# A change to a kernel

A Trainium2 kernel in Tile. Each change is traced through the code before it is run; then its result is given, and at the end why.

## The inputs

From the reference program:

~~~python
D_MODEL = 1024
BATCH = 1
SEQ = 1024
DEPTH = 1
MIX_WIDTH = D_MODEL
CONV_WIDTH = MIX_WIDTH // 2
FFT_WIDTH = MIX_WIDTH - CONV_WIDTH
GROUP_DIM = 64
CONV_HEADS = CONV_WIDTH // GROUP_DIM
FFT_GROUPS = FFT_WIDTH // GROUP_DIM
IN_PROJ_WIDTH = 3 * CONV_WIDTH + FFT_WIDTH
CONV_K = 3
MEM_LEN = 256
XATTN_HEADS = 4
XATTN_HEAD_DIM = D_MODEL // XATTN_HEADS
N_EXPERTS = 32
TOP_K = 4
D_EXPERT = D_MODEL
SWIGLU_LIMIT = 7.0
SWIGLU_ALPHA = 1.702
ROW_BLOCK = 128
EPS = 1e-5
kernel_name = "hymba_conv_fnet_xmem_moe_encoder"
_drawn_inputs = setup_inputs
def setup_inputs(seed: int = 0) -> dict:
    key = jax.random.key(seed)
    ks = jax.random.split(key, 24)
    f32 = jnp.float32
    def nrm(k, shape, scale):
        return jax.random.normal(k, shape, f32) * scale
    def gain(k, shape):
        return 1.0 + 0.02 * jax.random.normal(k, shape, f32)
    L = DEPTH
    return {
        "x": nrm(ks[0], (BATCH, SEQ, D_MODEL), 1.0),
        "mem": nrm(ks[1], (BATCH, MEM_LEN, D_MODEL), 1.0),
        "norm_mix": gain(ks[2], (L, D_MODEL)),
        "w_in": nrm(ks[3], (L, D_MODEL, IN_PROJ_WIDTH), D_MODEL ** -0.5),
        "conv_w": nrm(ks[4], (L, CONV_K, CONV_WIDTH), CONV_K ** -0.5),
        "g_conv_out": gain(ks[5], (L, CONV_WIDTH)),
        "g_fft_out": gain(ks[6], (L, FFT_WIDTH)),
        "w_out": nrm(ks[7], (L, MIX_WIDTH, D_MODEL), MIX_WIDTH ** -0.5),
        "norm_xattn": gain(ks[8], (L, D_MODEL)),
        "norm_mem": gain(ks[9], (L, D_MODEL)),
        "w_q": nrm(ks[10], (L, D_MODEL, D_MODEL), D_MODEL ** -0.5),
        "w_k": nrm(ks[11], (L, D_MODEL, D_MODEL), D_MODEL ** -0.5),
        "w_v": nrm(ks[12], (L, D_MODEL, D_MODEL), D_MODEL ** -0.5),
        "w_o": nrm(ks[13], (L, D_MODEL, D_MODEL), D_MODEL ** -0.5),
        "norm_ffn": gain(ks[14], (L, D_MODEL)),
        "w_router": nrm(ks[15], (L, D_MODEL, N_EXPERTS), D_MODEL ** -0.5),
        "b_router": nrm(ks[16], (L, N_EXPERTS), 0.01),
        "w_gate_up": nrm(ks[17], (L, N_EXPERTS, D_MODEL, 2 * D_EXPERT), D_MODEL ** -0.5),
        "b_gate_up": nrm(ks[18], (L, N_EXPERTS, 2 * D_EXPERT), 0.02),
        "w_down": nrm(ks[19], (L, N_EXPERTS, D_EXPERT, D_MODEL), D_EXPERT ** -0.5),
        "b_down": nrm(ks[20], (L, N_EXPERTS, D_MODEL), 0.02),
        "norm_final": gain(ks[21], (D_MODEL,)),
    }
def setup_inputs(seed=0):
    import zlib
    import numpy as np
    out = dict(_drawn_inputs(seed))
    spreads = {}
    factors = {'norm_xattn': 6.783,
     'norm_mem': 4.567,
     'b_gate_up': 20.724,
     'b_down': 23.789,
     'norm_final': 7.56,
     'norm_ffn': 5.135,
     'b_router': 6.892}
    for name, (base, spread) in spreads.items():
        noise = np.random.default_rng([zlib.crc32(name.encode()), seed]).standard_normal(out[name].shape)
        drawn = base * np.exp(spread * noise) if base else spread * noise
        out[name] = __import__('jax').numpy.asarray(drawn.astype(out[name].dtype))
    for name, factor in factors.items():
        out[name] = (out[name] * factor).astype(out[name].dtype)
    return out
~~~

## The kernel

This version passes the check below. Parts that the changes do not touch are left out, as marked.

~~~python
from contextlib import ExitStack
import numpy as np
import concourse.bass as bass
import concourse.tile as tile
from concourse import mybir
from concourse.bass import ds
from concourse._compat import with_exitstack
F32 = mybir.dt.float32
F32R = mybir.dt.float32r
BF16 = mybir.dt.bfloat16
I32 = mybir.dt.int32
U32 = mybir.dt.uint32
AF = mybir.ActivationFunctionType
ALU = mybir.AluOpType
AX = mybir.AxisListType
P = 128
S = 1024
D = 1024
KT = D // P
H2 = 512
HF = 256
NE = 32
ESTR = S + P
EPS = 1e-5
LIMIT = 7.0
ALPHA = 1.702
N64 = 2
N32 = 18
STATIC = NE - 1
EARLY = 6
NBLK = 64
RAWS = 9
HELD = 6
AHEAD = 4
V_GMIX, V_GXA, V_GMEM, V_GFFN, V_GC, V_GF, V_CW = 0, 8, 16, 24, 32, 36, 40
C_ID, C_TRI, C_COS, C_SIN, C_ALT = 0, 128, 256, 384, 512
def rem_rows(r):
    if r < N64 or r == STATIC:
        return 64
    return 32 if r < N32 else 0
def rank_order():
    heavy, light = list(range(N32)), list(range(N32, STATIC))
    n, nl = len(heavy) + len(light), len(light)
    order = [STATIC]
    for i in range(n):
        order.append(light.pop(0) if (i + 1) * nl // n > i * nl // n else heavy.pop(0))
    return order
@with_exitstack
def kernel_body(ctx: ExitStack, tc: tile.TileContext, A, out, dbg=None):
    nc = tc.nc
    PS = bass.MemoryType.PSUM
    cp = ctx.enter_context(tc.tile_pool(name="cp", bufs=1))
    dp = ctx.enter_context(tc.tile_pool(name="dp", bufs=1, space=bass.MemoryType.DRAM))
    mp = ctx.enter_context(tc.tile_pool(name="mp", bufs=1))
    mmp = ctx.enter_context(tc.tile_pool(name="mmp", bufs=4, space=PS))
    tpp = ctx.enter_context(tc.tile_pool(name="tpp", bufs=2, space=PS))
    smp = ctx.enter_context(tc.tile_pool(name="smp", bufs=2, space=PS))
    ordered = ExitStack()
    ordered.enter_context(tc.manual_schedule())
    def mm_bank(name="mm"):
        return mmp.tile([P, H2], F32, name=name, tag="mm")
    def tp_bank(name="tp"):
        return tpp.tile([P, H2], F32, name=name, tag="tp")
    def sm_bank(name="sm"):
        return smp.tile([P, H2], F32, name=name, tag="sm")
    def s8(name, shape, dt=F32):
        return mp.tile(list(shape), dt, name=name, tag="s8", bufs=20)
    def s4(name, shape, dt=F32):
        return mp.tile(list(shape), dt, name=name, tag="s4", bufs=7)
    def t2(name, shape=(P, H2), dt=F32):
        return mp.tile(list(shape), dt, name=name, tag="t2", bufs=6)
    def small(name, shape, dt=F32, bufs=1):
        return mp.tile(list(shape), dt, name=name, bufs=bufs)
    def dump(name, ap):
        if dbg and name in dbg:
            nc.gpsimd.dma_start(out=dbg[name], in_=ap)
    def f(ap):
        return ap.bitcast(F32)
    def rsqrt(dst, v, tmp):
        nc.vector.tensor_scalar(tmp.bitcast(I32), v.bitcast(I32), 1, None, op0=ALU.logical_shift_right)
        nc.vector.tensor_scalar(dst.bitcast(I32), tmp.bitcast(I32), -1.0, float(0x5F3759DF), op0=ALU.mult, op1=ALU.add)
        for _ in range(3):
            nc.vector.scalar_tensor_tensor(tmp, dst, v, dst, op0=ALU.mult, op1=ALU.mult)
            nc.vector.tensor_scalar(tmp, tmp, -0.5, 1.5, op0=ALU.mult, op1=ALU.add)
            nc.vector.tensor_tensor(dst, dst, tmp, op=ALU.mult)
    def split(src, dh, dl, scale=None):
        if scale is None:
            nc.scalar.activation(dh, src, AF.Copy)
            nc.vector.tensor_tensor(dl, src, f(dh), op=ALU.subtract)
        else:
            nc.scalar.activation(dh, src, AF.Copy, scale=scale)
            nc.vector.scalar_tensor_tensor(dl, src, scale, f(dh), op0=ALU.mult, op1=ALU.subtract)
    fill = []
    def mm3(ps, pairs, start=True, stop=True):
        n = len(pairs)
        for i, ((lh, ll), (rh, rl)) in enumerate(pairs):
            nc.tensor.matmul(ps, lh, rh, start=start and i == 0, stop=False)
            nc.tensor.matmul(ps, lh, rl, start=False, stop=False)
            nc.tensor.matmul(ps, ll, rh, start=False, stop=stop and i == n - 1)
            if fill:
                fill.pop(0)()
    def sum_cols(srcs):
        b = sm_bank("colps")
        k = 0
        for src in srcs:
            for j in range(src.shape[-1] // P):
                def one(k=k, s=src[:, j * P:(j + 1) * P]):
                    nc.tensor.matmul(b[:, k:k + 1], s, ones[:, 0:1], start=True, stop=True)
                fill.append(one)
                k += 1
        return b[:, :k]
# ... lines 112 to 124 left out
    def rms_diag(c):
        k = c.shape[-1]
        dg = t2("dg")
        nc.vector.tensor_tensor(dg[:, :k * P].rearrange("p (k t) -> p k t", k=k), ident[:, None, :].to_broadcast([P, k, P]),
                                c[:, :, None].to_broadcast([P, k, P]), op=ALU.mult)
        return dg[:, :k * P]
    def rms_row(dg, dst):
        ps = sm_bank("rowps")[:, :dg.shape[-1]]
        nc.tensor.matmul(ps, ones, dg, start=True, stop=True)
        nc.scalar.activation(dst, ps, AF.Copy)
    def sq_acc(src, acc, first, eng=nc.vector):
        n = src.shape[-1]
        if first:
            nc.scalar.activation(acc, src, AF.Square)
        else:
            q = t2("sq")
            nc.scalar.activation(q[:, :n], src, AF.Square)
            eng.tensor_tensor(acc, acc, q[:, :n], op=ALU.add)
    acc_d = dp.tile([S + P, D], F32, name="acc_d")
    h_d = dp.tile([S + P, D], F32, name="h_d")
    x1_d = dp.tile([2, KT, P, H2], F32, name="x1_d")
    tab_d = dp.tile([NE * ESTR, 2], I32, name="tab_d")
    ov_d = dp.tile([NBLK, 2], I32, name="ov_d")
    hs = [slice(h * H2, (h + 1) * H2) for h in range(2)]
# ... lines 149 to 156 left out
    def load_w(n, pieces=1, between=None):
        while len(raws) < min(n, len(specs)):
            src, kt = specs[len(raws)]
            raw = s4("wraw", [P, kt, S // kt])
            m = kt // pieces
            for q in range(pieces):
                nc.sync.dma_start(out=raw[:, q * m:(q + 1) * m], in_=src[:, q * m:(q + 1) * m])
                if between:
                    between(q)
            raws.append(raw)
    def split_part(raw, t, q, m):
        split(raw[:, q * m:(q + 1) * m], t[0][:, q * m:(q + 1) * m], t[1][:, q * m:(q + 1) * m])
    def new_part(i):
        kt = raws[i].shape[1]
        parts.append((s4("wh", [P, kt, S // kt], F32R), s4("wl", [P, kt, S // kt], F32R)))
        return parts[-1]
    def split_w(n):
        while len(parts) < min(n, len(specs)):
            i = len(parts)
            split_part(raws[i], new_part(i), 0, raws[i].shape[1])
    def next_w(ahead=1):
        i = used[0]
        used[0] += 1
        load_w(i + 2 + ahead)
        split_w(i + 1 + ahead)
        return parts[i]
    vec = cp.tile([P, 52], F32, name="vec")
    nc.scalar.dma_start(out=vec, in_=A["vec"])
    cst = cp.tile([P, 2 * P], F32, name="cst")
    ident = cst[:, C_ID:C_ID + P]
    ones = cp.tile([P, P], F32, name="ones")
    nc.vector.memset(ones, 1.0)
    nc.scalar.activation(ones[:, 0:1], ones[:, 0:1], AF.Copy)
    brt = cp.tile([P, NE], F32, name="brt")
    iot = cp.tile([P, NE], F32, name="iot")
    iote = cp.tile([P, NE], F32, name="iote")
    ioti = cp.tile([P, NE], I32, name="ioti")
    tri = cp.tile([P, P], BF16, name="tri")
    oneb = cp.tile([P, P], BF16, name="oneb")
    msum = cp.tile([P, NE], F32, name="msum")
    msb = cp.tile([P, NE], BF16, name="msb")
    tokid = cp.tile([P, 8], I32, name="tokid")
    eid = cp.tile([64, 8], F32, name="eid")
    jd = cp.tile([P, 2], F32, name="jd")
    def consts():
        nc.scalar.dma_start(out=brt, in_=A["b_router"].partition_broadcast(P))
        nc.scalar.dma_start(out=eid, in_=A["eid"])
        nc.scalar.dma_start(out=jd, in_=A["jd"])
        nc.gpsimd.iota(ioti, pattern=[[1, NE]], base=0, channel_multiplier=0)
        nc.gpsimd.iota(tokid, pattern=[[P, 8]], base=P, channel_multiplier=1)
        nc.vector.tensor_copy(iot, ioti)
        nc.vector.tensor_scalar(iote, iot, float(ESTR), None, op0=ALU.mult)
        nc.vector.tensor_copy(tri, cst[:, C_TRI:C_TRI + P])
        nc.vector.memset(oneb, 1.0)
        nc.vector.memset(msum, 0.0)
        nc.vector.memset(msb, 0.0)
# ... lines 213 to 216 left out
    def xk(h, k):
        return xh[h][k // 4][:, k % 4, :], xl[h][k // 4][:, k % 4, :]
    def load_x(h, g):
        for q in range(4):
            nc.sync.dma_start(out=xraw[h][g][:, q, :], in_=A["xT"][h, g * 4 + q])
    def split_x(h, kk):
        g, k = kk // 4, kk % 4
        split(xraw[h][g][:, k, :], xh[h][g][:, k, :], xl[h][g][:, k, :], scale=vec[:, V_GMIX + kk:V_GMIX + kk + 1])
    def sum_x(h, kk, sx):
        sq_acc(xraw[h][kk // 4][:, kk % 4, :], sx, kk == 0)
    def z_mm(w, h, bank=mm_bank):
        ps = bank()
        mm3(ps, [((w[0][:, k, :], w[1][:, k, :]), xk(h, k)) for k in range(KT)])
        return ps
    uT = [s8(f"uT{h}", [P, 4, H2]) for h in range(2)]
    def u_out(ps, ct, h):
        nc.vector.tensor_tensor(uT[h][:, ct, :], ps, row1[:, h, :], op=ALU.mult)
# ... lines 234 to 247 left out
    pu = [z_mm(w0, 0)]
# ... lines 249 to 278 left out
    AB = []
# ... lines 280 to 309 left out
    def fold_pe(ct):
        if not AB:
            AB.extend([[s8(f"ab{i}{q}", [P, 4, H2], F32R) for q in range(2)] for i in range(2)])
        th, tl = folds[ct][:, :4, :], folds[ct][:, 4:, :]
        for i in range(2):
            ps = mm_bank()
            for j in range(4):
                s = slice((j % 2) * P, (j % 2 + 1) * P)
                mm3(ps[:, j * P:(j + 1) * P], [((th[:, 2 * i + j // 2, s], tl[:, 2 * i + j // 2, s]),
                                                (chd[:, i, 0, :], chd[:, i, 1, :]))])
            split(ps, AB[i][0][:, ct, :], AB[i][1][:, ct, :])
# ... lines 321 to 354 left out
    def nothing():
        pass
    def fold_first():
        for i in range(2):
            split(cs[i], chd[:, i, 0, :], chd[:, i, 1, :])
        fold_dve(0)
    def fold_next(ct):
        def go():
            fold_pe(ct)
            if ct < 3:
                fold_dve(ct + 1)
        return go
    dtab = []
    def dft_tables():
        dtab.extend([s8("dth", [P, 8, HF], F32R), s8("dtl", [P, 8, HF], F32R)])
        for i in range(4):
            raw = t2("dtr")
            nc.sync.dma_start(out=raw, in_=A["dft"][:, i * H2:(i + 1) * H2])
            rv = raw.rearrange("p (a b) -> p a b", a=2)
            split(rv, dtab[0][:, 2 * i:2 * i + 2, :], dtab[1][:, 2 * i:2 * i + 2, :])
# ... lines 375 to 378 left out
    def mem_k(k):
        return mraw[0][:, k, :] if k < 4 else mraw[k // 2 - 1][:, k % 2, :]
    def load_mem():
        mraw.append(s4("memr", [P, 4, HF]))
        nc.sync.dma_start(out=mraw[0], in_=A["memT"][:, 0:4, :])
        for g in range(2):
            mraw.append(t2("memr2", [P, 2, HF]))
            nc.sync.dma_start(out=mraw[1 + g], in_=A["memT"][:, 4 + 2 * g:6 + 2 * g, :])
    mem = {}
    def mem_squares():
        mq = mem["q"] = t2("mq", [P, 2, HF])
        for k in range(KT):
            nc.scalar.activation(mq[:, min(k, 1), :], mem_k(k), AF.Square)
            if k:
                nc.vector.tensor_tensor(mq[:, 0, :], mq[:, 0, :], mq[:, 1, :], op=ALU.add)
    def mem_rms():
        mem["r"] = rms_diag(rms_cols(sum_cols([mem["q"][:, 0, :]]), D))
    def mem_norm():
        mq = mem["q"]
        rms_row(mem["r"], mq[:, 1, :])
        for k in range(KT):
            nc.vector.scalar_tensor_tensor(mem_k(k), mem_k(k), vec[:, V_GMEM + k:V_GMEM + k + 1], mq[:, 1, :],
                                           op0=ALU.mult, op1=ALU.mult)
# ... lines 402 to 405 left out
    def seq_mm(ct):
        sb = []
        for i in range(2):
            ps = mm_bank()
            for j in range(2):
                mm3(ps[:, j * HF:(j + 1) * HF],
                    [((AB[i][0][:, ct, (2 * j + nt) * P:(2 * j + nt + 1) * P], AB[i][1][:, ct, (2 * j + nt) * P:(2 * j + nt + 1) * P]),
                      (dtab[0][:, (2 * i + j) * 2 + nt, :], dtab[1][:, (2 * i + j) * 2 + nt, :])) for nt in range(2)])
            sb.append(ps)
        return sb
# ... lines 416 to 447 left out
    def mem_mm():
        wh, wl = next_w()
        ps = tp_bank()
        mm3(ps[:, :HF], [((wh[:, k, :], wl[:, k, :]), (mh[:, k, :], ml[:, k, :])) for k in range(KT)])
        return ps
    def mem_out(j, ps):
        if j < KT:
            split(ps[:, :HF], kth[:, j, :], ktl[:, j, :])
        else:
            nc.scalar.activation(vT[:, j - KT, :], ps[:, :HF], AF.Copy)
    sq = {0: sq0[0], 1: sq0[1]}
    ps = {}
# ... lines 460 to 462 left out
        ps[j] = mem_mm()
# ... lines 464 to 501 left out
    def logit_scale():
        rs = rms_cols(sum_cols(row4), D, 256.0)
        nrs = small("nrs", [P, 8])
        nc.vector.tensor_scalar(nrs, rs, -1.0, None, op0=ALU.mult)
        sc.extend([rs, nrs])
    pT, late = [], []
    def flush():
        while late:
            late.pop(0)()
# ... lines 511 to 513 left out
        for hh in range(2):
# ... lines 515 to 527 left out
        st = small("st", [P, 8], bufs=4)
# ... lines 529 to 550 left out
            def back(pr=pr, h=h, tsl=tsl):
                if pt[h] is None:
                    pt[h] = (s8(f"pth{hp}{h}", [P, 4, H2], F32R), s8(f"ptl{hp}{h}", [P, 4, H2], F32R))
                tb = tp_bank()
                for j in range(4):
                    nc.tensor.transpose(tb[:, j * P:(j + 1) * P], pr[:, j * P:(j + 1) * P], ident)
                split(tb.rearrange("p (a b) -> p a b", a=4), pt[h][0][:, :, tsl], pt[h][1][:, :, tsl])
# ... lines 558 to 560 left out
    def split_v(t):
        if t == 5:
            vt.extend([s8("vth", [P, KT, HF], F32R), s8("vtl", [P, KT, HF], F32R)])
        if t >= 5 and t < 7:
            s = slice((t - 5) * 4, (t - 4) * 4)
            split(vT[:, s, :], vt[0][:, s, :], vt[1][:, s, :])
    M = scores_matrix(0)
    logit_scale()
    scores(0, M, lambda t: None)
    M = scores_matrix(1)
    scores(1, M, split_v)
    VW = []
# ... lines 573 to 594 left out
    gff = s4("gff", [P, D])
# ... lines 596 to 603 left out
    tiles = [dict() for _ in range(8)]
    BT = []
    def tile_a(t, x2, c0):
        T = tiles[t]
        tsl = slice(t * P - c0, t * P - c0 + P)
        T["xt"] = s4("xt", [P, D])
        T["ht"] = s4("ht", [P, D])
        T["lp"] = sm_bank("lgps")
        for q in range(2):
            tb = tp_bank()
            for j in range(4):
                nc.tensor.transpose(tb[:, j * P:(j + 1) * P], x2(q * 4 + j)[:, tsl], ident)
            nc.scalar.activation(T["xt"][:, q * H2:(q + 1) * H2], tb, AF.Copy)
        for k in range(KT):
            nc.tensor.matmul(T["lp"][:, :NE], x2(k)[:, tsl], wr[:, k, :], start=k == 0, stop=k == KT - 1)
        T["r3"] = small("r3", [P, 4], bufs=2)
        nc.scalar.activation(T["ht"], T["xt"], AF.Square, accum_out=T["r3"][:, 0:1])
    def tile_b(t):
        T = tiles[t]
        r3 = T["r3"]
        nc.vector.tensor_scalar(r3[:, 0:1], r3[:, 0:1], 1.0 / D, EPS, op0=ALU.mult, op1=ALU.add)
        rsqrt(r3[:, 1:2], r3[:, 0:1], r3[:, 2:3])
        lg = small("lg", [P, NE], bufs=2)
        nc.vector.scalar_tensor_tensor(lg, T["lp"][:, :NE], r3[:, 1:2], brt, op0=ALU.mult, op1=ALU.add)
        nc.gpsimd.tensor_scalar(T["ht"], T["xt"], r3[:, 1:2], None, op0=ALU.mult)
        nc.gpsimd.tensor_tensor(T["ht"], T["ht"], gff, op=ALU.mult)
        nc.scalar.dma_start(out=h_d[(t + 1) * P:(t + 2) * P, :], in_=T["ht"])
        w = T["w"] = small("rt", [P, 32], bufs=2)
        ix = small("rix", [P, 8], U32, bufs=2)
        nc.vector.max(out=w[:, 0:8], in_=lg)
        nc.vector.max_index(out=ix, in_max=w[:, 0:8], in_values=lg)
        nc.vector.tensor_scalar(w[:, 8:9], w[:, 0:1], -1.0, None, op0=ALU.mult)
        nc.scalar.activation(w[:, 9:13], w[:, 0:4], AF.Exp, bias=w[:, 8:9], accum_out=w[:, 13:14])
        nc.vector.tensor_copy(w[:, 16:20], ix[:, 0:4])
        oh = T["oh"] = mp.tile([P, 4, NE], F32, name="oh", tag="oh", bufs=3)
        nc.vector.tensor_tensor(oh, iot[:, None, :].to_broadcast([P, 4, NE]),
                                w[:, 16:20, None].to_broadcast([P, 4, NE]), op=ALU.is_equal)
        mk = T["mk"] = small("mk", [P, NE], bufs=2)
        nc.vector.tensor_reduce(mk, oh.rearrange("p k e -> p e k"), axis=AX.X, op=ALU.add)
        T["mkb"] = small("mkb", [P, NE], BF16, bufs=2)
        nc.vector.tensor_copy(T["mkb"], mk)
        nc.vector.reciprocal(w[:, 14:15], w[:, 13:14])
        nc.vector.tensor_scalar(w[:, 24:28], w[:, 9:13], w[:, 14:15], None, op0=ALU.mult)
        ow = mp.tile([P, 4, NE], F32, name="ow", tag="oh", bufs=3)
        nc.vector.tensor_tensor(ow, oh, w[:, 24:28, None].to_broadcast([P, 4, NE]), op=ALU.mult)
        T["wd"] = small("wd", [P, NE], bufs=2)
        nc.vector.tensor_reduce(T["wd"], ow.rearrange("p k e -> p e k"), axis=AX.X, op=ALU.add)
    def tile_c(t):
        T = tiles[t]
        ps = T["ps"] = sm_bank("posps")
        nc.tensor.matmul(ps[:, :NE], tri, T["mkb"], start=True, stop=False)
        nc.tensor.matmul(ps[:, :NE], oneb, msb, start=False, stop=True)
        nc.tensor.transpose(ps[:NE, HF:HF + P], T["wd"], ident)
        T["wdT"] = t2("wdT", [NE, P])
        nc.scalar.activation(T["wdT"], ps[:NE, HF:HF + P], AF.Copy)
    def tile_d(t):
        T = tiles[t]
        w, oh = T["w"], T["oh"]
        nc.vector.tensor_tensor(msum, msum, T["mk"], op=ALU.add)
        nc.vector.tensor_copy(msb, msum)
        sb = small("sb", [P, NE], bufs=2)
        nc.vector.tensor_tensor(sb, T["ps"][:, :NE], iote, op=ALU.add)
        nc.vector.tensor_tensor(oh, oh, sb[:, None, :].to_broadcast([P, 4, NE]), op=ALU.mult)
        nc.vector.tensor_reduce(w[:, 20:24], oh, axis=AX.X, op=ALU.add)
        sl = small("slot", [P, 4], I32, bufs=4)
        nc.vector.tensor_copy(sl, w[:, 20:24])
        pl = small("pl", [P, 4, 2], I32, bufs=4)
        nc.vector.tensor_copy(pl[:, :, 0], tokid[:, t:t + 1].to_broadcast([P, 4]))
        nc.vector.tensor_copy(f(pl[:, :, 1]), w[:, 24:28])
        spacer = small("spacer", [1, 4])
        for k in range(4):
            i = nc.gpsimd.indirect_dma_start(out=tab_d[:, :], out_offset=bass.IndirectOffsetOnAxis(ap=sl[:, k:k + 1], axis=0),
                                             in_=pl[:, k, :], in_offset=None)
            for o in scat:
                tc.declare_no_dep(i.ins, o.ins, reason="slots are distinct")
            scat.append(i)
            nc.gpsimd.memset(spacer, 0.0)
    def tile_e(t):
        T = tiles[t]
        for c in range(2):
            ps = mm_bank("bd")
            nc.tensor.matmul(ps, T["wdT"], bdn[:, hs[c]], start=True, stop=True)
            nc.vector.tensor_tensor(T["xt"][:, hs[c]], ps, T["xt"][:, hs[c]], op=ALU.add)
        nc.scalar.dma_start(out=acc_d[(t + 1) * P:(t + 2) * P, :], in_=T["xt"])
    order = rank_order()
    ready, ex = [False, False], []
    st = [None] * NE
    ch = {}
    nload, nsplit = [0], [0]
    dead = [0]
    def prologue(i):
        r = order[i]
        m = rem_rows(r)
        e = 0 if r == STATIC else nc.sync.value_load(ordr[0:1, r:r + 1], min_val=0, max_val=NE - 1)
        s = st[i] = dict(r=r, m=m, G=128 // m if m else 0, src=A["w_exp"][ds(e, 1)].rearrange("o j p f -> (o j) p f"), e=e)
        if r != STATIC:
            tables(i)
            if m:
                rem_tables(i)
    def gather(dst, src, idx, m):
        nc.gpsimd.indirect_dma_start(out=dst[:m], out_offset=None, in_=src[:, :],
                                     in_offset=bass.IndirectOffsetOnAxis(ap=idx[:m, 0:1], axis=0))
    def scatter_add(dst, idx, src):
        nc.gpsimd.indirect_dma_start(out=dst, out_offset=bass.IndirectOffsetOnAxis(ap=idx, axis=0),
                                     in_=src, in_offset=None, compute_op=ALU.add)
    def tables(i):
        s = st[i]
        s["idx"] = small("idx", [P, 2], I32, bufs=3)
        nc.sync.dma_start(out=s["idx"], in_=tab_d[ds(s["e"] * ESTR, P), :])
        s["xg"] = s4("xg", [P, D])
        gather(s["xg"], h_d if i else h_d[:(EARLY + 1) * P], s["idx"], P)
    def rem_tables(i):
        s = st[i]
        m, G = s["m"], s["G"]
        idr = s["idr"] = small("idr", [P, 2], I32, bufs=2)
        for g in range(G):
            nc.sync.dma_start(out=idr[g * m:(g + 1) * m], in_=tab_d[ds(s["e"] * ESTR + P, m), :])
        s["xgr"] = s4("xgr", [P, D])
        gather(s["xgr"], h_d, idr, m)
    def load_more():
        while nload[0] < NE * 12 and nload[0] - dead[0] < RAWS:
            q = nload[0]
            if q == NE * 12 - 12 + HELD and not ready[1]:
                return
            i, j = q // 12, q % 12
            if j == 0:
                if i and not ready[0]:
                    return
                prologue(i)
            raw = s8("raw", [P, 4, H2])
            nc.sync.dma_start(out=raw, in_=st[i]["src"][j].rearrange("p (k f) -> p k f", k=4))
            ch[q] = [raw, None, None]
            nload[0] += 1
    def split_to(n):
        while nsplit[0] < min(n, nload[0]):
            q = nsplit[0]
            c = ch[q]
            c[1], c[2] = s8("eh", [P, 4, H2], F32R), s8("el", [P, 4, H2], F32R)
            split(c[0], c[1], c[2])
            nsplit[0] += 1
            if not st[q // 12]["m"]:
                dead[0] += 1
    def glu(hdst, pg, pu, n, m):
        g, sg, u = t2("g"), t2("sg"), t2("u")
        nc.vector.tensor_scalar(g[:m, :n], pg, LIMIT, None, op0=ALU.min)
        nc.scalar.activation(sg[:m, :n], g[:m, :n], AF.Sigmoid, scale=ALPHA)
        nc.vector.tensor_scalar(u[:m, :n], pu, LIMIT, -LIMIT, op0=ALU.min, op1=ALU.max)
        nc.vector.tensor_tensor(g[:m, :n], g[:m, :n], sg[:m, :n], op=ALU.mult)
        nc.vector.scalar_tensor_tensor(hdst, u[:m, :n], 1.0, g[:m, :n], op0=ALU.add, op1=ALU.mult)
    def transpose_split(src, dst, q):
        tb = tp_bank()
        for j in range(4):
            nc.tensor.transpose(tb[:, j * P:(j + 1) * P], src(j), ident)
        tv = tb.rearrange("p (a b) -> p a b", a=4)
        split(tv, dst[:, 0, q * 4:q * 4 + 4, :], dst[:, 1, q * 4:q * 4 + 4, :])
    def x_main(i, q):
        s = st[i]
        if q == 0:
            s["xt"] = s8("xthl", [P, 2, KT, P], F32R)
        transpose_split(lambda j: s["xg"][:, (q * 4 + j) * P:(q * 4 + j + 1) * P], s["xt"], q)
    def x_rem(i):
        s = st[i]
        m = s["m"]
        xr = s["xr"] = s4("xrt", [P, KT, m])
        idf = small("idf", [P, 1], bufs=2)
        s["ids"] = small("ids", [P, 1], I32, bufs=2)
        nc.vector.tensor_copy(idf, s["idr"][:, 0:1])
        nc.vector.scalar_tensor_tensor(s["ids"], idf, float(s["G"]), jd[:, 0:1] if m == 32 else jd[:, 1:2],
                                       op0=ALU.mult, op1=ALU.add)
        tb = tp_bank()
# ... lines 774 to 789 left out
        _, wh, wl = ch[12 * i + j]
        ps = s[key]
# ... lines 792 to 810 left out
        ps = s[key]
        lhs = s["xr"] if j < 8 else s["hr"]
# ... lines 813 to 817 left out
    def glu_main(i, c):
        s = st[i]
        s[f"h{c}"] = t2("hh")
        glu(s[f"h{c}"], s[f"g{c}"], s[f"u{c}"], H2, P)
    def h_main(i, c):
        s = st[i]
        if c == 0:
            s["ht"] = s8("hthl", [P, 2, KT, P], F32R)
        transpose_split(lambda j: s[f"h{c}"][:, j * P:(j + 1) * P], s["ht"], c)
    def glu_rem(i, c):
        s = st[i]
        n = 2 * H2 // s["G"]
        s[f"hr{c}"] = t2("hr")
        glu(s[f"hr{c}"][:64, :n], s[f"r{c}"][:64, :n], s[f"r{c}"][64:, :n], n, 64)
# ... lines 832 to 837 left out
        tb = tp_bank()
        for j in range(n // P):
            nc.tensor.transpose(tb[:, j * 64:(j + 1) * 64], s[f"hr{c}"][:64, j * P:(j + 1) * P], ident[:64, :64])
        dst = s["hr"][:, c * 4:c * 4 + 4, :]
# ... lines 842 to 846 left out
    def y_main(i):
        s = st[i]
        y = s4("y", [P, D])
        for c in range(2):
            nc.scalar.activation(y[:, hs[c]], s[f"d{c}"], AF.Copy, scale=f(s["idx"][:, 1:2]))
        scatter_add(acc_d[:, :], s["idx"][:, 0:1], y)
    def y_rem(i):
        s = st[i]
        n = 2 * H2 // s["G"]
        yr = t2("yr")
        nc.scalar.activation(yr[:, :n], s["rd"][:, :n], AF.Copy, scale=f(s["idr"][:, 1:2]))
        scatter_add(acc_d.rearrange("r (b w) -> (r b) w", w=n), s["ids"], yr[:, :n])
    def expert(i, hook=None, last=False):
        s = st[i]
        m, postponed = s["m"], s["r"] == STATIC
        inline = m and not postponed
        for j in range(12):
            q = 12 * i + j
            load_more()
            if hook and j in hook:
                hook[j]()
            main_mm(i, j)
            if m and j % 2 and not (postponed and j < 8):
                rem_mm(i, j)
            if j == 3:
                glu_main(i, 0)
            if j == 4 and inline:
                glu_rem(i, 0)
            if j == 5:
                h_main(i, 0)
            if j == 6 and inline:
                h_rem(i, 0)
            if j == 7:
                glu_main(i, 1)
                if postponed:
                    x_rem(i)
                    for p in (1, 3):
                        rem_mm(i, p)
                    glu_rem(i, 0)
                    load_more()
                    for p in (5, 7):
                        rem_mm(i, p)
                    glu_rem(i, 1)
                    load_more()
                    h_rem(i, 0)
            if j == 8:
                h_main(i, 1)
                if inline:
                    glu_rem(i, 1)
            if j == 9:
                if m:
                    h_rem(i, 1)
                if i + 1 < NE:
                    x_main(i + 1, 0)
            if j == 10 and i + 1 < NE:
                x_main(i + 1, 1)
                if st[i + 1]["m"]:
                    x_rem(i + 1)
            if j == 11 and not last:
                y_main(i)
                if m:
                    y_rem(i)
            load_more()
            split_to(q + (AHEAD if j in (2, 6) else AHEAD + 1))
    def early():
        ps = sm_bank("exps")
        nc.tensor.matmul(ps[:, 0:1], oneb, msb[:, 0:1], start=True, stop=True)
        e = small("ex", [P, 1])
        nc.vector.tensor_scalar(e, ps[:, 0:1], -1.0, float(P), op0=ALU.mult, op1=ALU.add)
        nc.vector.tensor_scalar(e, e, 0.0, None, op0=ALU.max)
        nc.vector.tensor_tensor(iote[:, 0:1], iote[:, 0:1], e, op=ALU.add)
        ex.append(e)
    def bias_table():
        BT.append(s8("BT", [P, 2 * D], F32R))
        nc.vector.memset(f(BT[0]), 0.0)
        for q in range(2):
            braw = s4("braw", [64, D])
            for i in range(2):
                nc.scalar.dma_start(out=braw[i * 32:(i + 1) * 32], in_=A["b_gate_up"][:, q * D:(q + 1) * D])
            qs = slice(q * D, (q + 1) * D)
            nc.scalar.activation(BT[0][:64, qs], braw, AF.Copy)
            nc.vector.tensor_tensor(BT[0][32:64, qs], braw[32:64], f(BT[0][32:64, qs]), op=ALU.subtract)
    def x2_chunk(c0, cn, hooks):
# ... lines 930 to 937 left out
        for ft in range(KT):
# ... lines 939 to 942 left out
            V = VW[ft // 4]
# ... lines 944 to 949 left out
    def step(t, x2, c0):
        if t > 0:
            tile_c(t - 1)
        tile_a(t, x2, c0)
        if t > 0:
            tile_d(t - 1)
        tile_b(t)
        if t > 0:
            tile_e(t - 1)
# ... lines 959 to 961 left out
    def early_rows():
        tile_c(5)
        tile_d(5)
        tile_e(5)
        early()
# ... lines 967 to 983 left out
    def count_order():
        ps = sm_bank("cntps")
# ... lines 986 to 1004 left out
        ready[0] = True
# ... lines 1006 to 1012 left out
        nc.vector.tensor_scalar(sel, iob, float(P), None, op0=ALU.mult)
# ... lines 1014 to 1027 left out
        nc.vector.tensor_copy(ordr[:, NE:NE + 1], ps4[:1, 2 * NBLK:2 * NBLK + 1])
        nc.scalar.dma_start(out=ov_d.rearrange("(o b) c -> o b c", o=1), in_=lst)
        dump("ordr", ordr)
        dump("tab", tab_d)
        dump("lst", ov_d)
    def h0():
        tile_c(6)
        tile_d(6)
    def h1():
        tile_b(7)
        tile_e(6)
    def h2():
        tile_c(7)
        tile_d(7)
    def h3():
        tile_e(7)
        count_order()
    def h4():
        rem_tables(0)
    expert(0, {1: h0, 2: h1, 3: h2, 4: h3, 5: h4})
    expert(1)
    nblk = nc.values_load(ordr[0:1, NE:NE + 1], min_val=0, max_val=NBLK)
    for i in range(2, NE - 1):
        expert(i)
    ordered.close()
    with tc.For_i(0, nblk, 1) as it:
        row = small("row", [1, 2], I32)
        nc.sync.dma_start(out=row, in_=ov_d[ds(it, 1), :])
        e = nc.sync.value_load(row[0:1, 0:1], min_val=0, max_val=NE - 1)
        base = nc.sync.value_load(row[0:1, 1:2], min_val=0, max_val=NE * ESTR - P)
        idx = small("idx", [P, 2], I32, bufs=3)
        nc.sync.dma_start(out=idx, in_=tab_d[ds(base, P), :])
        x = s4("oxg", [P, D])
        gather(x, h_d, idx, P)
        xt, ht = s4("oxt", [P, KT, P]), s4("oht", [P, KT, P])
        for q in range(2):
            tb = tp_bank()
            for j in range(4):
                nc.tensor.transpose(tb[:, j * P:(j + 1) * P], x[:, (q * 4 + j) * P:(q * 4 + j + 1) * P], ident)
            nc.scalar.activation(xt[:, q * 4:q * 4 + 4, :], tb.rearrange("p (a b) -> p a b", a=4), AF.Copy)
        src = A["w_exp"][ds(e, 1)].rearrange("o j p f -> (o j) p f")
        oraw = [s8("oraw", [P, 4, H2]) for _ in range(2)]
        def prod(lhs, js, bias):
            ps = mm_bank()
            if bias is not None:
                brow = t2("brow")
                nc.sync.dma_start(out=brow[0:1], in_=A["b_gate_up"][ds(e, 1), bias:bias + H2])
                nc.tensor.matmul(ps, ones[0:1, :], brow[0:1], start=True, stop=False)
            for g in range(2):
                raw = oraw[g]
                nc.sync.dma_start(out=raw, in_=src[js[g]].rearrange("p (k f) -> p k f", k=4))
                for k in range(4):
                    nc.tensor.matmul(ps, lhs[:, g * 4 + k, :], raw[:, k, :], start=bias is None and g == 0 and k == 0,
                                     stop=g == 1 and k == 3)
            return ps
        for c in range(2):
            pg = prod(xt, (4 * c, 4 * c + 2), c * H2)
            pu = prod(xt, (4 * c + 1, 4 * c + 3), D + c * H2)
            hh = t2("hh")
            glu(hh, pg, pu, H2, P)
            tb = tp_bank()
            for j in range(4):
                nc.tensor.transpose(tb[:, j * P:(j + 1) * P], hh[:, j * P:(j + 1) * P], ident)
            nc.scalar.activation(ht[:, c * 4:c * 4 + 4, :], tb.rearrange("p (a b) -> p a b", a=4), AF.Copy)
        yo = s4("yo", [P, D])
        for c in range(2):
            pd = prod(ht, (8 + c, 10 + c), None)
            nc.scalar.activation(yo[:, hs[c]], pd, AF.Copy, scale=f(idx[:, 1:2]))
        scatter_add(acc_d[:, :], idx[:, 0:1], yo)
    ordered.enter_context(tc.manual_schedule())
    z = NE - 1
    ready[1] = True
    gfin = s4("gfin", [P, D])
    nc.scalar.dma_start(out=gfin, in_=A["norm_final"].partition_broadcast(P))
    base = s4("base", [P, D])
    gather(base, acc_d, st[z]["idx"], P)
    def norm_rows(a, q, r, eng):
        nc.scalar.activation(q, a, AF.Square, accum_out=r[:, 0:1])
        nc.vector.tensor_scalar(r[:, 0:1], r[:, 0:1], 1.0 / D, EPS, op0=ALU.mult, op1=ALU.add)
        rsqrt(r[:, 1:2], r[:, 0:1], r[:, 2:3])
        eng.tensor_scalar(a, a, r[:, 1:2], None, op0=ALU.mult)
        eng.tensor_tensor(a, a, gfin, op=ALU.mult)
    fa = []
    def final_load():
        if len(fa) < 8:
            t = len(fa)
            fa.append(s4("fa", [P, D]))
            nc.sync.dma_start(out=fa[t], in_=acc_d[(t + 1) * P:(t + 2) * P, :])
    def final(t):
        def go():
            if t == 0:
                final_load()
                final_load()
            final_load()
            norm_rows(fa[t], s4("fq", [P, D]), small("fr", [P, 4], bufs=4), nc.gpsimd)
            nc.sync.dma_start(out=out[(t + 1) * P:(t + 2) * P, :], in_=fa[t])
        return go
    expert(z, {j + 2: final(j) for j in range(8)}, last=True)
    s = st[z]
    for c in range(2):
        nc.vector.scalar_tensor_tensor(base[:, hs[c]], s[f"d{c}"], f(s["idx"][:, 1:2]), base[:, hs[c]], op0=ALU.mult, op1=ALU.add)
    norm_rows(base, s4("fq", [P, D]), small("fr", [P, 4], bufs=4), nc.vector)
    nc.gpsimd.indirect_dma_start(out=out[:, :], out_offset=bass.IndirectOffsetOnAxis(ap=s["idx"][:, 0:1], axis=0),
                                 in_=base, in_offset=None)
    ordered.close()
def _tables():
    n = np.arange(256)
    tabs = []
    for fn in (np.cos, np.sin):
        for e in range(2):
            t = fn(2.0 * np.pi * ((n[:, None] * (2 * n[None, :] + e)) % S) / S).astype(np.float32)
            tabs.append(t.reshape(2, P, 256).transpose(1, 0, 2).reshape(P, H2))
    dft = np.concatenate(tabs, axis=1)
    c = np.arange(P)
    same = (c[:, None] // 64) == (c[None, :] // 64)
    a64 = 2.0 * np.pi * (((c[:, None] % 64) * (c[None, :] % 64)) % 64) / 64
    cst = np.zeros((P, 768), np.float32)
    cst[:, C_ID:C_ID + P] = np.eye(P)
    cst[:, C_TRI:C_TRI + P] = c[:, None] < c[None, :]
    cst[:, C_COS:C_COS + P] = np.where(same, np.cos(a64), 0.0) / 256.0
    cst[:, C_SIN:C_SIN + P] = np.where(same, np.sin(a64), 0.0) / 256.0
    cst[:, C_ALT:C_ALT + 256] = np.where(n % 2, -1.0, 1.0)[None, :]
    eid = np.zeros((64, 8), np.float32)
    e = np.arange(64) % NE
    eid[:, 0] = e
    eid[:, 1] = e != 0
    eid[:, 2] = np.where(e == 0, -64.0, 0.0)
    eid[:, 3] = [P + rem_rows(r) for r in e]
    eid[:, 4] = e == 0
    jd = np.stack([c // 32, c // 64], 1).astype(np.float32)
    return dict(dft=dft, cst=cst, eid=eid, jd=jd)
def _cols(w, n):
    return w.reshape(w.shape[0] // P, P, w.shape[1] // n, n).transpose(2, 1, 0, 3)
def _heads(w):
    return w.reshape(4, 2, P, 2, H2).transpose(0, 3, 2, 1, 4)
def layout(inputs):
    a = {k: np.asarray(v) for k, v in inputs.items()}
    def col(v):
        return v.reshape(-1, P).T
# ... lines 1167 to 1186 left out
def kernel(**inputs):
# ... lines 1188 to 1191 left out
    for name, a in layout(inputs).items():
        arrays[f"in_{name}"] = a
        args[name] = nc.dram_tensor(f"in_{name}", a.shape, mybir.dt.from_np(a.dtype), kind="ExternalInput").ap()
    res = nc.dram_tensor("out_dram", (S + P, D), F32, kind="ExternalOutput").ap()
# ... lines 1196 to 1200 left out
~~~

## The check

Each version is built for the chip and then run in the instruction-level simulator with its race detector on. The run must end, and the outputs must be finite and agree with the reference within bounds. A version can fail by a data race, a semaphore race, a deadlock, NaN or inf, wrong values, a read of memory that it has not written, or a refusal by the build. The simulator fills memory that was never written with NaN and refuses most reads of bytes that still belong to an earlier tile. Tile gives a tile its slot at its first write; tiles of one tag take their slots in the order in which the code first writes them, while other ready work may be reordered; a deadlock over slots is found when the kernel is built.

## Change 1, to the kernel above

~~~diff
--- before.py
+++ after.py
@@ -30,7 +30,7 @@
 EARLY = 6
 NBLK = 64
 RAWS = 9
-HELD = 6
+BEYOND = 4
 AHEAD = 4
 V_GMIX, V_GXA, V_GMEM, V_GFFN, V_GC, V_GF, V_CW = 0, 8, 16, 24, 32, 36, 40
 C_ID, C_TRI, C_COS, C_SIN, C_ALT = 0, 128, 256, 384, 512
@@ -80,7 +80,11 @@
         nc.vector.tensor_scalar(tmp.bitcast(I32), v.bitcast(I32), 1, None, op0=ALU.logical_shift_right)
         nc.vector.tensor_scalar(dst.bitcast(I32), tmp.bitcast(I32), -1.0, float(0x5F3759DF), op0=ALU.mult, op1=ALU.add)
         for _ in range(3):
-            nc.vector.scalar_tensor_tensor(tmp, dst, v, dst, op0=ALU.mult, op1=ALU.mult)
+            if v.shape[-1] == 1:
+                nc.vector.scalar_tensor_tensor(tmp, dst, v, dst, op0=ALU.mult, op1=ALU.mult)
+            else:
+                nc.vector.tensor_tensor(tmp, dst, dst, op=ALU.mult)
+                nc.vector.tensor_tensor(tmp, tmp, v, op=ALU.mult)
             nc.vector.tensor_scalar(tmp, tmp, -0.5, 1.5, op0=ALU.mult, op1=ALU.add)
             nc.vector.tensor_tensor(dst, dst, tmp, op=ALU.mult)
     def split(src, dh, dl, scale=None):
@@ -625,8 +629,7 @@
         rsqrt(r3[:, 1:2], r3[:, 0:1], r3[:, 2:3])
         lg = small("lg", [P, NE], bufs=2)
         nc.vector.scalar_tensor_tensor(lg, T["lp"][:, :NE], r3[:, 1:2], brt, op0=ALU.mult, op1=ALU.add)
-        nc.gpsimd.tensor_scalar(T["ht"], T["xt"], r3[:, 1:2], None, op0=ALU.mult)
-        nc.gpsimd.tensor_tensor(T["ht"], T["ht"], gff, op=ALU.mult)
+        nc.vector.scalar_tensor_tensor(T["ht"], T["xt"], r3[:, 1:2], gff, op0=ALU.mult, op1=ALU.mult)
         nc.scalar.dma_start(out=h_d[(t + 1) * P:(t + 2) * P, :], in_=T["ht"])
         w = T["w"] = small("rt", [P, 32], bufs=2)
         ix = small("rix", [P, 8], U32, bufs=2)
@@ -686,7 +689,7 @@
             nc.vector.tensor_tensor(T["xt"][:, hs[c]], ps, T["xt"][:, hs[c]], op=ALU.add)
         nc.scalar.dma_start(out=acc_d[(t + 1) * P:(t + 2) * P, :], in_=T["xt"])
     order = rank_order()
-    ready, ex = [False, False], []
+    ready, ex = [False], []
     st = [None] * NE
     ch = {}
     nload, nsplit = [0], [0]
@@ -723,8 +726,6 @@
     def load_more():
         while nload[0] < NE * 12 and nload[0] - dead[0] < RAWS:
             q = nload[0]
-            if q == NE * 12 - 12 + HELD and not ready[1]:
-                return
             i, j = q // 12, q % 12
             if j == 0:
                 if i and not ready[0]:
@@ -1047,87 +1048,105 @@
     expert(0, {1: h0, 2: h1, 3: h2, 4: h3, 5: h4})
     expert(1)
     nblk = nc.values_load(ordr[0:1, NE:NE + 1], min_val=0, max_val=NBLK)
+    def beyond():
+        ordered.close()
+        with tc.For_i(0, nblk, 1) as it:
+            row = small("row", [1, 2], I32)
+            nc.sync.dma_start(out=row, in_=ov_d[ds(it, 1), :])
+            e = nc.sync.value_load(row[0:1, 0:1], min_val=0, max_val=NE - 1)
+            base = nc.sync.value_load(row[0:1, 1:2], min_val=0, max_val=NE * ESTR - P)
+            idx = small("idx", [P, 2], I32, bufs=3)
+            nc.sync.dma_start(out=idx, in_=tab_d[ds(base, P), :])
+            x = s4("oxg", [P, D])
+            gather(x, h_d, idx, P)
+            xt, ht = s4("oxt", [P, KT, P]), s4("oht", [P, KT, P])
+            for q in range(2):
+                tb = tp_bank()
+                for j in range(4):
+                    nc.tensor.transpose(tb[:, j * P:(j + 1) * P], x[:, (q * 4 + j) * P:(q * 4 + j + 1) * P], ident)
+                nc.scalar.activation(xt[:, q * 4:q * 4 + 4, :], tb.rearrange("p (a b) -> p a b", a=4), AF.Copy)
+            src = A["w_exp"][ds(e, 1)].rearrange("o j p f -> (o j) p f")
+            oraw = [s8("oraw", [P, 4, H2]) for _ in range(2)]
+            def prod(lhs, js, bias):
+                ps = mm_bank()
+                if bias is not None:
+                    brow = s4("brow", [1, H2])
+                    nc.sync.dma_start(out=brow, in_=A["b_gate_up"][ds(e, 1), bias:bias + H2])
+                    nc.tensor.matmul(ps, ones[0:1, :], brow, start=True, stop=False)
+                for g in range(2):
+                    raw = oraw[g]
+                    nc.sync.dma_start(out=raw, in_=src[js[g]].rearrange("p (k f) -> p k f", k=4))
+                    for k in range(4):
+                        nc.tensor.matmul(ps, lhs[:, g * 4 + k, :], raw[:, k, :], start=bias is None and g == 0 and k == 0,
+                                         stop=g == 1 and k == 3)
+                return ps
+            for c in range(2):
+                pg = prod(xt, (4 * c, 4 * c + 2), c * H2)
+                pu = prod(xt, (4 * c + 1, 4 * c + 3), D + c * H2)
+                hh = t2("hh")
+                glu(hh, pg, pu, H2, P)
+                tb = tp_bank()
+                for j in range(4):
+                    nc.tensor.transpose(tb[:, j * P:(j + 1) * P], hh[:, j * P:(j + 1) * P], ident)
+                nc.scalar.activation(ht[:, c * 4:c * 4 + 4, :], tb.rearrange("p (a b) -> p a b", a=4), AF.Copy)
+            yo = s4("yo", [P, D])
+            for c in range(2):
+                pd = prod(ht, (8 + c, 10 + c), None)
+                nc.scalar.activation(yo[:, hs[c]], pd, AF.Copy, scale=f(idx[:, 1:2]))
+            scatter_add(acc_d[:, :], idx[:, 0:1], yo)
+        ordered.enter_context(tc.manual_schedule())
     for i in range(2, NE - 1):
-        expert(i)
-    ordered.close()
-    with tc.For_i(0, nblk, 1) as it:
-        row = small("row", [1, 2], I32)
-        nc.sync.dma_start(out=row, in_=ov_d[ds(it, 1), :])
-        e = nc.sync.value_load(row[0:1, 0:1], min_val=0, max_val=NE - 1)
-        base = nc.sync.value_load(row[0:1, 1:2], min_val=0, max_val=NE * ESTR - P)
-        idx = small("idx", [P, 2], I32, bufs=3)
-        nc.sync.dma_start(out=idx, in_=tab_d[ds(base, P), :])
-        x = s4("oxg", [P, D])
-        gather(x, h_d, idx, P)
-        xt, ht = s4("oxt", [P, KT, P]), s4("oht", [P, KT, P])
-        for q in range(2):
-            tb = tp_bank()
-            for j in range(4):
-                nc.tensor.transpose(tb[:, j * P:(j + 1) * P], x[:, (q * 4 + j) * P:(q * 4 + j + 1) * P], ident)
-            nc.scalar.activation(xt[:, q * 4:q * 4 + 4, :], tb.rearrange("p (a b) -> p a b", a=4), AF.Copy)
-        src = A["w_exp"][ds(e, 1)].rearrange("o j p f -> (o j) p f")
-        oraw = [s8("oraw", [P, 4, H2]) for _ in range(2)]
-        def prod(lhs, js, bias):
-            ps = mm_bank()
-            if bias is not None:
-                brow = t2("brow")
-                nc.sync.dma_start(out=brow[0:1], in_=A["b_gate_up"][ds(e, 1), bias:bias + H2])
-                nc.tensor.matmul(ps, ones[0:1, :], brow[0:1], start=True, stop=False)
-            for g in range(2):
-                raw = oraw[g]
-                nc.sync.dma_start(out=raw, in_=src[js[g]].rearrange("p (k f) -> p k f", k=4))
-                for k in range(4):
-                    nc.tensor.matmul(ps, lhs[:, g * 4 + k, :], raw[:, k, :], start=bias is None and g == 0 and k == 0,
-                                     stop=g == 1 and k == 3)
-            return ps
-        for c in range(2):
-            pg = prod(xt, (4 * c, 4 * c + 2), c * H2)
-            pu = prod(xt, (4 * c + 1, 4 * c + 3), D + c * H2)
-            hh = t2("hh")
-            glu(hh, pg, pu, H2, P)
-            tb = tp_bank()
-            for j in range(4):
-                nc.tensor.transpose(tb[:, j * P:(j + 1) * P], hh[:, j * P:(j + 1) * P], ident)
-            nc.scalar.activation(ht[:, c * 4:c * 4 + 4, :], tb.rearrange("p (a b) -> p a b", a=4), AF.Copy)
-        yo = s4("yo", [P, D])
-        for c in range(2):
-            pd = prod(ht, (8 + c, 10 + c), None)
-            nc.scalar.activation(yo[:, hs[c]], pd, AF.Copy, scale=f(idx[:, 1:2]))
-        scatter_add(acc_d[:, :], idx[:, 0:1], yo)
-    ordered.enter_context(tc.manual_schedule())
+        expert(i, {BEYOND: beyond} if i == NE - 2 else None)
     z = NE - 1
-    ready[1] = True
-    gfin = s4("gfin", [P, D])
-    nc.scalar.dma_start(out=gfin, in_=A["norm_final"].partition_broadcast(P))
-    base = s4("base", [P, D])
-    gather(base, acc_d, st[z]["idx"], P)
-    def norm_rows(a, q, r, eng):
-        nc.scalar.activation(q, a, AF.Square, accum_out=r[:, 0:1])
-        nc.vector.tensor_scalar(r[:, 0:1], r[:, 0:1], 1.0 / D, EPS, op0=ALU.mult, op1=ALU.add)
-        rsqrt(r[:, 1:2], r[:, 0:1], r[:, 2:3])
-        eng.tensor_scalar(a, a, r[:, 1:2], None, op0=ALU.mult)
-        eng.tensor_tensor(a, a, gfin, op=ALU.mult)
-    fa = []
+    fa, fr = [], []
+    fin = {}
+    def scale_cols(r, n):
+        nc.vector.tensor_scalar(r[:, 0, :n], r[:, 0, :n], 1.0 / D, EPS, op0=ALU.mult, op1=ALU.add)
+        rsqrt(r[:, 1, :n], r[:, 0, :n], r[:, 2, :n])
     def final_load():
-        if len(fa) < 8:
-            t = len(fa)
-            fa.append(s4("fa", [P, D]))
-            nc.sync.dma_start(out=fa[t], in_=acc_d[(t + 1) * P:(t + 2) * P, :])
-    def final(t):
+        gfin = fin["g"] = s4("gfin", [P, D])
+        nc.scalar.dma_start(out=gfin, in_=A["norm_final"].partition_broadcast(P))
+        base = fin["base"] = s4("base", [P, D])
+        gather(base, acc_d, st[z]["idx"], P)
+        for q in range(4):
+            fa.append(s8("fa", [P, 2, D]))
+            nc.sync.dma_start(out=fa[q], in_=acc_d[(2 * q + 1) * P:(2 * q + 3) * P, :].rearrange("(a p) d -> p a d", a=2))
+    def final_squares(u):
         def go():
-            if t == 0:
-                final_load()
-                final_load()
-            final_load()
-            norm_rows(fa[t], s4("fq", [P, D]), small("fr", [P, 4], bufs=4), nc.gpsimd)
-            nc.sync.dma_start(out=out[(t + 1) * P:(t + 2) * P, :], in_=fa[t])
+            fr.append(small("fr", [P, 3, 4], bufs=2))
+            for t in range(4):
+                nc.scalar.activation(t2("fq", [P, D], BF16), fa[2 * u + t // 2][:, t % 2, :], AF.Square, accum_out=fr[u][:, 0, t:t + 1])
         return go
-    expert(z, {j + 2: final(j) for j in range(8)}, last=True)
-    s = st[z]
-    for c in range(2):
+    def final_cols(u):
+        return lambda: scale_cols(fr[u], 4)
+    def final_store(q):
+        def go():
+            for a in range(2):
+                t = (q % 2) * 2 + a
+                nc.vector.scalar_tensor_tensor(fa[q][:, a, :], fa[q][:, a, :], fr[q // 2][:, 1, t:t + 1], fin["g"], op0=ALU.mult, op1=ALU.mult)
+            nc.sync.dma_start(out=out[(2 * q + 1) * P:(2 * q + 3) * P, :].rearrange("(a p) d -> p a d", a=2), in_=fa[q])
+        return go
+    def last_add(c):
+        s, base = st[z], fin["base"]
+        if c == 0:
+            fin["r"] = small("fr", [P, 3, 4], bufs=2)
+        r = fin["r"]
         nc.vector.scalar_tensor_tensor(base[:, hs[c]], s[f"d{c}"], f(s["idx"][:, 1:2]), base[:, hs[c]], op0=ALU.mult, op1=ALU.add)
-    norm_rows(base, s4("fq", [P, D]), small("fr", [P, 4], bufs=4), nc.vector)
-    nc.gpsimd.indirect_dma_start(out=out[:, :], out_offset=bass.IndirectOffsetOnAxis(ap=s["idx"][:, 0:1], axis=0),
+        nc.scalar.activation(t2("fq", [P, D], BF16)[:, :H2], base[:, hs[c]], AF.Square, accum_out=r[:, 0, 2 + c:3 + c])
+    def seq(*fs):
+        def go():
+            for g in fs:
+                g()
+        return go
+    expert(z, {2: final_load, 4: final_squares(0), 5: seq(final_cols(0), final_store(0)), 6: final_store(1),
+               8: final_squares(1), 9: seq(final_cols(1), final_store(2)), 10: final_store(3),
+               11: lambda: last_add(0)}, last=True)
+    last_add(1)
+    base, r = fin["base"], fin["r"]
+    nc.vector.tensor_tensor(r[:, 0, 0:1], r[:, 0, 2:3], r[:, 0, 3:4], op=ALU.add)
+    scale_cols(r, 1)
+    nc.vector.scalar_tensor_tensor(base, base, r[:, 1, 0:1], fin["g"], op0=ALU.mult, op1=ALU.mult)
+    nc.gpsimd.indirect_dma_start(out=out[:, :], out_offset=bass.IndirectOffsetOnAxis(ap=st[z]["idx"][:, 0:1], axis=0),
                                  in_=base, in_offset=None)
     ordered.close()
 def _tables():
~~~

### Trace

1. Hunks in order.
 - `HELD` goes and `BEYOND = 4` comes.
 - `rsqrt` gets a two-instruction form for wide `v`.
 - `tile_b` computes `T["ht"]` with one Vector instruction.
 - `ready` shrinks to one entry, and `load_more` loses its stop at `NE * 12 - 12 + HELD`.
 - The `For_i` loop moves into `beyond()`, run as hook 4 of `expert(30)`. It touches s8 (`oraw` twice), s4 (`oxg`, `oxt`, `oht`, `brow`, `yo`), t2, `idx`, mm and tp banks. `brow` moves from t2 to s4.
 - The tail is rewritten: four `fa` tiles in s8, `fq` in t2, `fr` with 2 bufs, `last_add`, one indirect store.

2. `rsqrt`. For width 1 the instruction is unchanged. Otherwise `tmp = dst*dst`, then `tmp = tmp*v`, the same product as `(dst*v)*dst` up to rounding. Was the old form wrong for wide `v`? It took `v` as the scalar, one value per partition; the new branch takes it as a tensor, one value per column for [P,4]. All operands are fp32 in SBUF. Closed.

3. `tile_b`. `(xt * r3) * gff` has the same factors and order. `r3[:, 1:2]` is written by `rsqrt` before it, `gff` is an s4 tile filled earlier, and the store from nc.scalar follows the write as before. The two Pool instructions removed carried no other duty. Closed.

4. Which experts surround the hook? In `rank_order`, n = 31 and nl = 13. At i = 30: 31*13//31 = 13 against 390//31 = 12, so `order[31]` is light, m = 0. At i = 29: 390//31 = 12 against 377//31 = 12, so `order[30]` is the last heavy one, r = 17, m = 32. At i = 28: 12 against 364//31 = 11, so `order[29]` is light. Expert 30 thus keeps its raws until `rem_mm`.

5. How does `dead` move for expert 30? `split_to` adds to it only if m is 0. The body of `rem_mm` is left out, but it is called on odd j only, six times for 12 chunks, and loading must reach chunk 383. That fits two chunks per call. At the end of j = 3, chunks 360 to 363 are dead: `dead` = 364. The `load_more()` there loads while `nload - dead < 9`, so `nload` = 373. The old stop was at 378 and would not act here either. Chunk 372 runs `prologue(31)`, allowed by `ready[0]`. Nine raw tiles are live: 364 to 372.

6. How many split pairs? At j = 2, q = 362, `split_to(366)` adds nothing, since j = 1 had already reached 361 + 5 = 366. At j = 3, q = 363, `split_to(q + AHEAD + 1)` is 368. Chunks 364 to 367 have `eh` and `el` and none has been read by `main_mm` yet: 8 slots.

7. Other s8 tiles at the start of j = 4: `xthl` of expert 30, made by `x_main(30, 0)` at j = 9 of expert 29. It should feed `main_mm` for j below 8, since `hthl` is complete only at j = 8. `BT` is an s8 tile of 8 KiB holding every expert's gate/up bias. Its readers are in left-out lines, but expert 31 has a bias too, and no other copy of the table in SBUF is printed. The count is 9 + 8 + 1 + 1 = 19 of `bufs=20`.

8. Is that model of the pool believable? At the end of j = 5, pairs for chunks 366 to 369 take 8, there are 9 raws again, 366 to 374, and `h_main` has added `hthl`: 9 + 8 + `xthl` + `hthl` + `BT` = 20. The regular maximum equals the pool exactly, so it agrees with the passing code.

9. The loop in `beyond()` is built at the start of j = 4, after `load_more()` and before `main_mm(30, 4)`. It makes `oraw = [s8("oraw", ...) for _ in range(2)]`. In the first `prod`, g = 0 writes `oraw[0]` and reads it; g = 1 writes `oraw[1]`. The next `prod` writes `oraw[0]` again, so `oraw[0]` is not released at the first write of `oraw[1]`. Two slots are needed at once and one is free: 19 + 2 = 21.

10. Can something release a slot before or inside the loop? The 8 pair tiles are read by `main_mm` at j = 4 to 7, the raws 364 and 365 by `rem_mm(30, 5)`, `xthl` by `main_mm` at j = 4 to 7: all written in the code after `beyond()`. Raw 372 was first written before `oraw`, and its split comes at j = 8. None of these reads likely comes ahead of the loop: tiles of one tag take their slots in the order of the code, and `main_mm(30, 4)` first writes a new mm bank after those of the loop. `oraw[1]` waits for a release that sits behind the loop. That is a cycle over slots.

11. Did the old position fit? At the end of expert 30, `split_to(371 + 5)` gives 376: four pairs, 8 slots. The light raws 372 to 375 are dead, and loading stopped at 378, leaving 2 raws. With `xthl` and `BT` that is 12, plus 2 for `oraw` is 14. The removed stop and the boundary position had kept ample room.

12. Other pools at the hook. s4: `xg` of 31 and `xrt` of 30 live, plus at most five in the loop: 7 of 7. t2: `hh` of c = 0 plus `hh`, `g`, `sg`, `u`: 5 of 6. `idx`: experts 30, 31 and the loop: 3 of 3. mm: g0 and u0 were consumed by `glu_main(30, 0)` at j = 3, and the loop holds two. These fit; the remainder bank is not shown.

13. The tail. At j = 2 of expert 31, `nsplit` = 378 and `nload` = 384: 6 raws + 8 + `xthl` + `BT` = 16, plus four `fa` = 20. It fits. `fr` slot 0 is last read by `final_store(1)` at j = 6, before `fin["r"]` at j = 11. `last_add(0)` at j = 11 needs d0, whose chunks are 8 and 10, done. `gfin` is loaded at j = 2 and first read at j = 5. The column sums r[:, 0, 2] and r[:, 0, 3] are written before they are added. No fault shows here.

14. Weighing: the tail, `rsqrt` and `tile_b` look sound. The s8 pool at `BEYOND = 4` is one slot short on every schedule. The forecast is a slot deadlock found at the build; the residual doubt is the unseen lifetime of `BT` and the unseen `dead` updates.

Verdict before the run: it deadlocks (chance of passing: 19 in 100).

### Result

The version deadlocked.

~~~text
DeadlockException: Deadlock detected!
Tile oxg_17704 (needed by I-17670, BassTileLoopBlock from kernel.py::1053) is waiting for a slot of tag 's4' of pool 'mp' (bufs=7); only 2 of that tag's slots are held (by xg_17655, xrt_17491), but this control-flow block can't start until as many are free as its body uses.
If the tiles on a line above must be live at the same time, raise bufs= for their tag or give some of them another tag.
  line 1215, in kernel: with tile.TileContext(nc) as tc:
~~~

## Trying a fix

The message says that `oxg`, the first s4 tile of the loop at line 1053, waits although only `xg` and `xrt` hold slots of `s4` (bufs=7): the control-flow block needs as many free slots as its body uses, and 5 are too few. The body makes `oxg`, `oxt`, `oht`, four `brow` and `yo`, eight s4 tiles over 7 slots. `xg` of expert 31 is read by `x_main(31, ...)` at j = 9 and 10 of expert 30, and `xrt` likely by `rem_mm` at j = 5 and 7, all behind the hook. The line `expert(i, {BEYOND: beyond} if i == NE - 2 else None)` with `BEYOND = 4` set this off. Step 11 shows the boundary as the roomy place. A repair has to supply all 7 s4 slots, and two s8 slots against step 9's one; raising bufs would cost space, while hook 0 of expert 31 supplies both.

~~~diff
--- before.py
+++ after.py
@@ -31,5 +31,5 @@
 NBLK = 64
 RAWS = 9
-BEYOND = 4
+BEYOND = 0
 AHEAD = 4
 V_GMIX, V_GXA, V_GMEM, V_GFFN, V_GC, V_GF, V_CW = 0, 8, 16, 24, 32, 36, 40
@@ -1097,5 +1097,5 @@
         ordered.enter_context(tc.manual_schedule())
     for i in range(2, NE - 1):
-        expert(i, {BEYOND: beyond} if i == NE - 2 else None)
+        expert(i)
     z = NE - 1
     fa, fr = [], []
@@ -1139,5 +1139,5 @@
                 g()
         return go
-    expert(z, {2: final_load, 4: final_squares(0), 5: seq(final_cols(0), final_store(0)), 6: final_store(1),
+    expert(z, {BEYOND: beyond, 2: final_load, 4: final_squares(0), 5: seq(final_cols(0), final_store(0)), 6: final_store(1),
                8: final_squares(1), 9: seq(final_cols(1), final_store(2)), 10: final_store(3),
                11: lambda: last_add(0)}, last=True)
~~~

At hook 0 of expert 31, `xg`, `xrt`, `hh` and the product banks have had their last readers issued, so s4, t2 and mm are free for the loop. The s8 count is 8 raws (376 to 383), 8 split tiles, `xthl` and `BT`, 18, plus two `oraw`: exactly 20. The loop still adds to `acc_d` before `final_load`. The risk is an unseen s8 tile or a fault in the new tail; both look unlikely. Chance of passing: 83 in 100.

The patched version passed the check.

The run confirms that the loop's block finds its slots at hook 0 of expert 31; it does not prove the s8 count, which guesses at left-out lines (`BT`, `rem_mm`), and the patched version was not run on a chip. The patch cures the fault for the check and gives up the loop's place inside expert 30: the loop is back almost where the first kernel had it, behind only the first `load_more()` of expert 31. The sentence that a repair has to supply all 7 s4 slots holds only while the body stays as it is. With `brow` made once, outside `prod`, the body makes five s4 tiles, as many as were free at `BEYOND = 4`; its eight t2 tiles against five free slots would likely remain a shortage there. That is untested.

## Why change 1 failed

The rule is that a control-flow block reserves its slots before it starts, and the count it reserves is likely the `tile()` calls of its body capped at `bufs`. The first kernel's loop made twelve t2 tiles (four `brow`, two `hh`, six in `glu`) with `bufs=6` and passed.

In the first kernel the loop stood after expert 30, when `x_main(31, ...)` had read `xg` and `xrt` had likely had its last reader, and its body made only four s4 tiles.

On a chip. The build stops while the instructions are being ordered, so no program exists and nothing reaches a chip.

The trace in hindsight. The forecast was right. The message reports another tag, however: steps 9 and 10 blamed s8, while the reported shortage is in s4. What decided it was the count of slots that the block needs before it starts, together with step 10's idea that slots held across the loop are released only behind it.

Step 12 is false where it says "at most five in the loop: 7 of 7": the body makes eight s4 tiles, four of them `brow`. Its "5 of 6" counts too few as well: the loop makes eight t2 tiles, and a live `hh` leaves five slots free. Its "the loop holds two" for mm is the same slip, since six calls of `prod` make six banks, likely counted as all four of `bufs=4`. It counted names and peak life, likely not what a block reserves.

The s8 count of 19 stands as likely, resting on the left-out readers of `BT` and the left-out updates of `dead`. No run reported s8. The patched version moves the loop to a place where the same way of counting gives 18 held and two needed, so it does not tell whether s8 would have blocked at `BEYOND = 4`.

To carry over. When a `For_i` moves into code with live tiles, count for every tag all `tile()` calls its body makes, helper calls included and likely capped at `bufs`, and compare with the slots free there; peak life inside the body is not enough.
